# A change to a kernel

A Trainium2 kernel in Tile for eight cores. Each change is traced through the code before it is run; then its result is given, and at the end why.

## The inputs

From the reference program:

~~~python
D_MODEL = 1024
BATCH = 1
SEQ = 512
DEPTH = 1
HEAD_DIM = 64
ROT_DIM = HEAD_DIM // 4
ROPE_THETA = 500000.0
BLOCK = 128
A_Q_HEADS = 16
A_KV_HEADS = 4
A_WINDOW = 128
B_GROUPS = ((128, 1), (512, 4), (2048, 16))
B_NG = len(B_GROUPS)
B_HEADS_PER_GROUP = 4
B_HEADS = B_NG * B_HEADS_PER_GROUP
A_Q_W = A_Q_HEADS * HEAD_DIM
A_KV_W = A_KV_HEADS * HEAD_DIM
B_W = B_HEADS * HEAD_DIM
SPLITS = (A_Q_W, A_Q_W + A_KV_W, A_Q_W + 2 * A_KV_W, A_Q_W + 2 * A_KV_W + B_W, A_Q_W + 2 * A_KV_W + 2 * B_W)
IN_W = A_Q_W + 2 * A_KV_W + 3 * B_W
A_OUT_W = A_Q_W
B_OUT_W = B_HEADS_PER_GROUP * HEAD_DIM
N_BRANCH = 2
D_FF = ((8 * D_MODEL // 3 + 255) // 256) * 256
DN_ALPHA = (2 * DEPTH) ** 0.25
DN_BETA = (8 * DEPTH) ** -0.25
LN_EPS = 1e-5
NEG = -1e30
kernel_name = "hybrid_gated_window_dilated_encoder_layer"
_drawn_inputs = setup_float32
def setup_float32(seed: int = 0) -> dict:
    key = jax.random.key(0)
    ks = jax.random.split(key, 16)
    f32 = jnp.float32
    n = lambda k, shape, sc: jax.random.normal(k, shape, f32) * sc
    x = jax.random.normal(ks[0], (BATCH, SEQ, D_MODEL), f32)
    w_in = n(ks[1], (DEPTH, D_MODEL, IN_W), D_MODEL ** -0.5)
    col_scale = np.ones((IN_W,), np.float32)
    col_scale[SPLITS[1]:SPLITS[2]] = DN_BETA
    col_scale[SPLITS[4]:] = DN_BETA
    w_in = w_in * jnp.asarray(col_scale)
    a_sink = n(ks[2], (DEPTH, A_Q_HEADS), 0.5)
    w_gate = n(ks[3], (DEPTH, D_MODEL, N_BRANCH * D_MODEL), D_MODEL ** -0.5)
    b_gate = n(ks[4], (DEPTH, N_BRANCH * D_MODEL), 0.1)
    w_br_a = n(ks[5], (DEPTH, A_OUT_W, D_MODEL), A_OUT_W ** -0.5)
    w_br_b = n(ks[6], (DEPTH, B_OUT_W, D_MODEL), B_OUT_W ** -0.5)
    w_out = n(ks[7], (DEPTH, D_MODEL, D_MODEL), DN_BETA * D_MODEL ** -0.5)
    ln1_g = 1.0 + n(ks[8], (DEPTH, D_MODEL), 0.02)
    ln1_b = n(ks[9], (DEPTH, D_MODEL), 0.02)
    w_ff_gate = n(ks[10], (DEPTH, D_MODEL, D_FF), D_MODEL ** -0.5)
    w_ff_up = n(ks[11], (DEPTH, D_MODEL, D_FF), D_MODEL ** -0.5)
    w_ff_down = n(ks[12], (DEPTH, D_FF, D_MODEL), DN_BETA * D_FF ** -0.5)
    ln2_g = 1.0 + n(ks[13], (DEPTH, D_MODEL), 0.02)
    ln2_b = n(ks[14], (DEPTH, D_MODEL), 0.02)
    return {"x": x, "w_in": w_in, "a_sink": a_sink, "w_gate": w_gate, "b_gate": b_gate,
            "w_br_a": w_br_a, "w_br_b": w_br_b, "w_out": w_out, "ln1_g": ln1_g, "ln1_b": ln1_b,
            "w_ff_gate": w_ff_gate, "w_ff_up": w_ff_up, "w_ff_down": w_ff_down,
            "ln2_g": ln2_g, "ln2_b": ln2_b}
def setup_float32(seed=0):
    import zlib
    import numpy as np
    out = dict(_drawn_inputs(seed))
    spreads = {}
    factors = {'a_sink': 28.054,
     'w_gate': 5.626,
     'b_gate': 33.163,
     'w_br_a': 2.975,
     'w_br_b': 3.147,
     'ln1_g': 2.879,
     'ln1_b': 2.736,
     'ln2_g': 7.546,
     'ln2_b': 7.888}
    for name, (base, spread) in spreads.items():
        noise = np.random.default_rng([zlib.crc32(name.encode()), seed]).standard_normal(out[name].shape)
        drawn = base * np.exp(spread * noise) if base else spread * noise
        out[name] = __import__('jax').numpy.asarray(drawn.astype(out[name].dtype))
    for name, factor in factors.items():
        out[name] = (out[name] * factor).astype(out[name].dtype)
    return out
def setup_inputs():
    return {k: jnp.asarray(v).astype(jnp.bfloat16) for k, v in setup_float32(0).items()}
~~~

## The kernel

This version passes the check below. Parts that the changes do not touch are left out, as marked.

~~~python
import numpy as np
import ml_dtypes
import concourse.bass as bass
from concourse import mybir
BF = mybir.dt.bfloat16
F32 = mybir.dt.float32
AF = mybir.ActivationFunctionType
OP = mybir.AluOpType
AX = mybir.AxisListType
ALL = ("core_a", "core_b", "hbm")
GROUPS = [list(range(8))]
S, D = 512, 1024
ALPHA = 2.0 ** 0.25
EPS = 1e-5
NEG = -1e30
HC = ((0, 128), (256, 96), (128, 128))
ET = mybir.EngineType
ORDER = (
    "PQ RQ P1 RaQ TQ R1 P0 EQb Ra1 EQ Rc1 T1 P2 R0 Ea1 Ra0 Rc0 T0 Qa1 R2 Ea0 Ra2 Rc2 SA01 T2 Qa0 MA01 Ea2 XA01 "
    "SA10 NA01 Q0 MA10 DA01 XA10 ZA01 SA00 R4 VA01 Q1 NA10 Rc4 Ra4 DA10 MA00 ZA10 XA00 R5 T4 SA11 VA10 Ra5 g01 "
    "Rc5 E4 NA00 MA11 T5 n01 P3 DA00 E5 k01 XA11 SB0 R3 NA11 Rc3 Ra3 ZA00 DA11 T3 MB0 g00 VA00 Ea3 XB0 SA21 O0 "
    "MA21 ZA11 n00 SA20 NB0 XA21 k00 W0 SA30 MA20 g10 DB0 Gg0 NA21 VA11 XA20 DA21 NA20 Z0B0 MA30 n10 O1 DA20 "
    "V0B0 k10 Z1B0 SB1 W1 V1B0 XA30 ZA20 NA30 MB1 OB0 VA20 ZA21 SA31 WB0 VA21 g11 G0 DA30 XB1 MA31 gq0 O2 XA31 "
    "ZA30 NB1 YA0 n11 W2 DB1 TS k11 VA30 NA31 oB0 Gg1 DA31 Z1B1 Z0B1 t10 YB0 V1B1 V0B1 ZA31 OB1 t20 VA31 MX0 "
    "WB1 O3 m00 W3 WO0 G1 gq1 oB1 YA1 r_0 q_0 PM0 YB1 c10 t11 sq0 u_0 t21 ho0 MX1 hf0 HT0 m01 e00 WO1 Gb0 Ga0 "
    "r_1 FE00 q_1 PM1 FO00 c11 sq1 u_1 FO01 sl00 hf1 hm00 ho1 FO02 sl01 hm01 HT1 sl02 e01 hm02 Ga1 Gb1 "
)
ON_ACT = {"DA01", "DA11", "DB0", "E5", "W1", "W3", "WB0", "WB1", "m01"}
EA_DVE = {"Ea0", "Ea1"}
EV_DVE = {("A10", 0), ("A11", 0), ("A30", 0), ("B0", 1), ("B1", 1)}
def input_shard_spec():
    return {
        "w_gate": (None, None, ALL),
        "b_gate": (None, ALL),
        "w_ff_gate": (None, None, ALL),
        "w_ff_up": (None, None, ALL),
        "w_ff_down": (None, ALL, None),
    }
def _tables():
    bf = ml_dtypes.bfloat16
    half = 8
    inv = 500000.0 ** (-np.arange(half, dtype=np.float32) / half)
# ... lines 43 to 69 left out
def kernel(tc, ins, outs):
# ... lines 71 to 81 left out
    with tc.tile_pool(name="sb", bufs=1) as sb, tc.tile_pool(name="wk", bufs=4) as wk, \
# ... lines 83 to 85 left out
        cst = sb.tile([128, 384], BF, name="cst")
        ident = cst[:, 0:128]
        nc.sync.dma_start(out=ident, in_=d_cst[:, 0:128])
        xs = [sb.tile([128, 1024], BF, name=f"xs{i}") for i in range(4)]
        for i in range(4):
            nc.sync.dma_start(out=xs[i][:], in_=x[i * 128:(i + 1) * 128, :])
        wa = sb.tile([128, 8, 384], BF, name="wa")
        wo = sb.tile([128, 8, 448], BF, name="wo")
# ... lines 94 to 100 left out
        wg = sb.tile([128, 8, 256], BF, name="wg")
        nc.sync.dma_start(out=wg[:], in_=ins["w_gate"][0].rearrange("(j p) c -> p j c", p=128))
        bg = sb.tile([128, 256], BF, name="bg")
        nc.gpsimd.memset(bg[:], 0.0)
        nc.sync.dma_start(out=bg[0:1], in_=ins["b_gate"][:, :])
        mb = sb.tile([128, 2, 640], BF, name="mb")
        nc.sync.dma_start(out=mb[:], in_=d_mb[bass.ds(pid_s % 2, 1)].rearrange("o p (n c) -> p (o n) c", n=2))
        rn = sb.tile([128, 4, 32], F32, name="rn")
        nc.gpsimd.dma_start(out=rn[:], in_=d_rn[:, :].rearrange("p (n c) -> p n c", n=4))
        nc.gpsimd.dma_start(out=cst[:, 128:384], in_=d_cst[:, 128:384])
        ro = sb.tile([128, 2, 32], F32, name="ro")
        par_g = pid_g % 2
        nc.gpsimd.dma_start(out=ro[:], in_=d_ro[bass.ds(par_g, 1)].rearrange("o p (n c) -> p (o n) c", n=2))
        sink = sb.tile([128, 2], BF, name="sink")
        nc.gpsimd.dma_start(
            out=sink[:], in_=ins["a_sink"][0:1, bass.ds(pid_g * 2, 2)].broadcast_to([128, 2]))
        pair = sb.tile([128, 128], F32, name="pair")
        xr = sb.tile([128, 2, 256], BF, name="xr")
        lnp = {nm: sb.tile([128, 256], BF, name=nm) for nm in ("ln1_g", "ln1_b", "ln2_g", "ln2_b")}
        def load_rows():
            for p in range(2):
                nc.sync.dma_start(out=xr[:, p, :],
                                  in_=x[bass.ds(pid_s * 32 + 256 * p, 32), :].rearrange("t (c f) -> c t f", c=4))
            nc.sync.dma_start(out=pair[:], in_=d_pair[:, :])
            for nm, t in lnp.items():
                nc.sync.dma_start(out=t[:],
                                  in_=ins[nm][0:1, :].rearrange("o (c f) -> c o f", c=4).broadcast_to([4, 32, 256]))
        wbb = sb.tile([128, 4, 1024], BF, name="wbb")
        wba = [sb.tile([128, 4, 1024], BF, name=f"wba{i}") for i in range(2)]
# ... lines 130 to 132 left out
        warm = sb.tile([128, 512], BF, name="warm")
        nc.vector.memset(warm[:], 0.0)
        epst = sb.tile([128, 2], F32, name="epst")
        nc.vector.memset(epst[:, 0:1], 0.0)
        nc.vector.memset(epst[:, 1:2], EPS)
        mhalf = sb.tile([128, 1], F32, name="mhalf")
        nc.vector.memset(mhalf[:], -0.5)
        ones = sb.tile([128, 128], BF, name="ones")
        nc.vector.memset(ones[:], 0.0)
        nc.vector.memset(ones[0:1], 1.0)
        xT = sb.tile([128, 8, 512], BF, name="xT")
        stn = sb.tile([128, 4, 256], BF, name="stn")
        sto = sb.tile([128, 2, 512], BF, name="sto")
        vp = sb.tile([128, 4, 320], BF, name="vp")
        vpB = sb.tile([128, 2, 2, 128], BF, name="vpB")
# ... lines 148 to 151 left out
        qaT = sb.tile([128, 2, 512], BF, name="qaT")
        kT = sb.tile([128, 512], BF, name="kT")
        qb0T = sb.tile([128, 2, 128], BF, name="qb0T")
        qbT = sb.tile([128, 2, 2, 2, 128], BF, name="qbT")
        nc.vector.memset(qaT[64:128], 0.0)
        nc.gpsimd.memset(qbT[:], 0.0)
        kbT = sb.tile([128, 2, 128], BF, name="kbT")
        oo = [sb.tile([128, 8, 48], BF, name=f"oo{p}") for p in range(2)]
        rec = [sb.tile([128, 8, 48], BF, name=f"rec{p}") for p in range(2)]
        oBn = [sb.tile([128, 4, 32], BF, name=f"oBn{p}") for p in range(2)]
        gsb = sb.tile([128, 2, 2, 256], BF, name="gsb")
        gtmp = [sb.tile([32, 8, 256], BF, name=f"gtmp{p}") for p in range(2)]
        gq = sb.tile([128, 2, 2, 256], BF, name="gq")
        with tc.tile_pool(name="ps", bufs=2, space=bass.MemoryType.PSUM) as pp:
            NB = {"pj": 2, "S": 3, "PT": 2, "PO": 1}
            def bank(nm="pj", dt=F32, n=512):
                return pp.tile([128, 2048 // (4 if dt == F32 else 2)], dt, name=nm, bufs=NB[nm])
            def keep_warm(n, tag="PO"):
                ps = bank(tag)
                for _ in range(n):
                    nc.tensor.matmul(ps[:], lhsT=warm[:, 0:128], rhs=warm[:], start=True, stop=True)
            keep_warm(8)
            for i in range(4):
                pt = bank(("S", "PT", "S", "PT")[i], dt=BF)
                for k in range(8):
                    nc.tensor.transpose(pt[:, k * 128:(k + 1) * 128], xs[i][:, k * 128:(k + 1) * 128], ident)
                src = pt[:].rearrange("p (k t) -> p k t", k=8)
                dst = xT[:, :, i * 128:(i + 1) * 128]
                nc.vector.tensor_copy(dst[:, 0:4], src[:, 0:4])
                nc.scalar.copy(dst[:, 4:8], src[:, 4:8])
            gps, gth = {}, {}
            dum = wk.tile([128, 2], F32, name="dum")
            def op_g(p, q):
                ps = gps[p, q] = bank("PT")
                lw = xT[:, :, p * 256:(p + 1) * 256].rearrange("p k (m q) -> p k q m", q=2)
                for k in range(8):
                    nc.tensor.matmul(ps[:, 0:256], lhsT=lw[:, k, q], rhs=wg[:, k, :], start=(k == 0), stop=False)
                nc.tensor.matmul(ps[:, 0:256], lhsT=ones[:, :], rhs=bg[:, :], start=False, stop=True)
            def op_n(p, q):
                gth[p, q] = wk.tile([128, 256], F32, name="th", bufs=2)
                nc.scalar.activation(gth[p, q][:], gps[p, q][:, 0:256], AF.Tanh, scale=0.5)
            def op_k(p, q):
                nc.gpsimd.tensor_scalar(gsb[:, p, q], gth[p, q][:], 0.5, 0.5, op0=OP.mult, op1=OP.add)
            def send_g(p):
                with tc.collective(replica_groups=GROUPS, shared_outs=[gtmp[p][:]], sems=1, stream=f"g{p}") as cc:
                    inc = cc.remote_dma_broadcast_einops(gtmp[p][:], gsb[:, p], remote_sem=cc.sems[0],
                                                         rearrange="R (S a) q f -> S (a q) R f")
                    cc.wait_inc(cc.sems[0], inc, acquire=[gtmp[p][:]])
            def op_gq(p):
                for cq in range(4):
                    nc.vector.tensor_copy(gq[cq * 32:cq * 32 + 32, p],
                                          gtmp[p][:].rearrange("t (b c) f -> t c b f", b=2)[:, cq])
            rot = {}
            def rope(n, ps, nseg, tab):
                seg = ps[:, 0:nseg * 64].rearrange("p (s d) -> p s d", d=64)
                ta, tb = rot[n] = [wk.tile([128, 5, 16], F32, name=nm) for nm in ("ta", "tb")]
                bc = lambda a, b: tab[:, a:b].unsqueeze(1).broadcast_to([128, nseg, b - a])
                nc.vector.tensor_tensor(ta[:, 0:nseg], seg[:, :, 0:16], bc(0, 16), op=OP.mult)
                nc.vector.tensor_tensor(tb[:, 0:nseg, 0:8], seg[:, :, 8:16], bc(16, 24), op=OP.mult)
                nc.vector.tensor_tensor(tb[:, 0:nseg, 8:16], seg[:, :, 0:8], bc(24, 32), op=OP.mult)
            def op_Rc(n):
                ta, tb = rot[n]
                for sl, dv in nat_dests(n) if n < 4 else own_dests(n - 4):
                    nc.vector.tensor_tensor(dv[:, :, 0:16], ta[:, sl], tb[:, sl], op=OP.add)
            def rope_tail(ps, nseg, dests):
                seg = ps[:, 0:nseg * 64].rearrange("p (s d) -> p s d", d=64)
                for sl, dv in dests:
                    nc.scalar.copy(dv[:, :, 16:64], seg[:, sl, 16:64])
            wout = [sb.tile([128, 2, 1024], BF, name=f"wout{i}") for i in range(4)]
            def load_wout(i):
                nc.sync.dma_start(out=wout[i][:], in_=ins["w_out"][0][i * 256:(i + 1) * 256].rearrange("(j p) c -> p j c", p=128))
# ... lines 223 to 225 left out
            wgu = sb.tile([128, 8, 736], BF, name="wgu")
            wfd = sb.tile([128, 3, 1024], BF, name="wfd")
            def load_ff(p):
                if p == 0:
                    nc.gpsimd.tensor_copy(wout[3][0:1, 0, 0:2], oo[0][0:1, 7, 46:48])
                    load_wout(3)
                    load_rows()
                elif p == 1:
                    nc.gpsimd.tensor_copy(wgu[0:1, 0, 0:2], oo[1][0:1, 7, 46:48])
                    nc.sync.dma_start(out=wgu[:, :, 0:352], in_=ins["w_ff_gate"][0].rearrange("(j p) c -> p j c", p=128))
                    nc.sync.dma_start(out=wgu[:, :, 384:736], in_=ins["w_ff_up"][0].rearrange("(j p) c -> p j c", p=128))
                else:
                    nc.scalar.copy(wfd[0:1, 0, 0:2], rows[1].st[0:1, 0:2])
                    for hc, (o, m) in enumerate(HC):
                        nc.sync.dma_start(out=wfd[0:m, hc, :], in_=ins["w_ff_down"][0][o:o + m])
            pj, tr = {}, {}
            TR = "PO"
            def nat_dests(n):
                return [(slice(0, 2), stn[:, n, 128:256].rearrange("p (h d) -> p h d", d=64))]
            def own_dests(e):
                sv = sto[:, e].rearrange("p (s d) -> p s d", d=64)
                return [(slice(0, 2), sv[:, 1:3]), (slice(2, 5), sv[:, 5:8])]
            def op_PQ():
                ps = pj["q"] = bank()
                for n in range(4):
                    for k in range(8):
                        nc.tensor.matmul(ps[:, n * 128:n * 128 + 128], lhsT=xT[:, k, n * 128:(n + 1) * 128],
                                         rhs=wa[:, k, 0:128], start=(k == 0), stop=(k == 7), skip_group_check=True)
            def op_RQ():
                seg = pj["q"][:].rearrange("p (n s d) -> p n s d", n=4, d=64)
                ta = wk.tile([128, 4, 2, 16], F32, name="taq", bufs=1)
                tb = wk.tile([128, 4, 2, 16], F32, name="tbq", bufs=1)
                bc = lambda a, b: rn[:, :, a:b].unsqueeze(2).broadcast_to([128, 4, 2, b - a])
                nc.vector.tensor_tensor(ta[:], seg[:, :, :, 0:16], bc(0, 16), op=OP.mult)
                nc.vector.tensor_tensor(tb[:, :, :, 0:8], seg[:, :, :, 8:16], bc(16, 24), op=OP.mult)
                nc.vector.tensor_tensor(tb[:, :, :, 8:16], seg[:, :, :, 0:8], bc(24, 32), op=OP.mult)
                dq = stn[:, :, 0:128].rearrange("p n (s d) -> p n s d", d=64)
                nc.vector.tensor_tensor(dq[:, :, :, 0:16], ta[:], tb[:], op=OP.add)
            def op_RaQ():
                nc.scalar.copy(stn[:, :, 0:128].rearrange("p n (s d) -> p n s d", d=64)[:, :, :, 16:64],
                               pj["q"][:].rearrange("p (n s d) -> p n s d", n=4, d=64)[:, :, :, 16:64])
            def op_TQ():
                pt = tr["q"] = bank(TR, dt=BF)
                for n in range(4):
                    nc.tensor.transpose(pt[:, n * 128:(n + 1) * 128], stn[:, n, 0:128], ident)
            def op_EQ(h):
                cp(False, qaT[0:64, h], tr["q"][h * 64:h * 64 + 64, 0:512], 0.125)
            def op_P(n):
                ps = pj[n] = bank()
                for k in range(8):
                    nc.tensor.matmul(ps[:, 0:256], lhsT=xT[:, k, n * 128:(n + 1) * 128], rhs=wa[:, k, 128:384],
                                     start=(k == 0), stop=(k == 7))
            def op_R(n):
                if n < 4:
                    rope(n, pj[n], 2, rn[:, n])
                else:
                    rope(n, pj[n], 5, ro[:, n - 4])
            def op_Ra(n):
                if n < 4:
                    rope_tail(pj[n], 2, nat_dests(n))
                    nc.scalar.copy(vp[:, n, 64:320].rearrange("p (s d) -> p s d", d=128)[:, :, 0:64],
                                   pj[n][:, 128:256].rearrange("p (s d) -> p s d", d=64))
                else:
                    rope_tail(pj[n], 5, own_dests(n - 4))
                    nc.scalar.copy(vpB[:, n - 4, :, 0:64], pj[n][:, 320:448].rearrange("p (g d) -> p g d", d=64))
            def op_T(n):
                pt = tr[n] = bank(TR, dt=BF)
                if n < 4:
                    nc.tensor.transpose(pt[:, 0:128], stn[:, n, 128:256], ident)
                else:
                    for m in range(4):
                        nc.tensor.transpose(pt[:, m * 128:(m + 1) * 128], sto[:, n - 4, m * 128:(m + 1) * 128], ident)
            def op_E(n):
                act = f"E{n}" in ON_ACT
                e = n - 4
                for h in range(3):
                    dst = qb0T if h == 0 else qbT[:, h - 1, :, e]
                    cp(act, dst[:, :, e * 64:e * 64 + 64],
                       tr[n][:, h * 128:(h + 1) * 128].rearrange("p (q t) -> p q t", q=2), 0.125)
                cp(act, kbT[:, e], tr[n][:, 384:512])
            def op_Ea(n):
                cp(f"Ea{n}" not in EA_DVE, kT[:, n * 128:(n + 1) * 128], tr[n][:, 0:128])
            par = pid_p % 2
            xo = xT[:].rearrange("q k (v e p) -> q k p e v", e=2, p=2)
            def op_Qa(e):
                pj[4 + e] = bank()
                own_mm(e, 0, 192)
            def op_Q(e):
                own_mm(e, 192, 448)
            def own_mm(e, a, b):
                for k in range(8):
                    nc.tensor.matmul(pj[4 + e][:, a:b], rhs=wo[:, k, a:b], start=(k == 0), stop=(k == 7),
                                     lhsT=xo[:, k, bass.ds(par, 1), e, :].rearrange("q o v -> q (o v)"),
                                     skip_group_check=True)
            class Chain:
                t = None
                def __init__(self):
                    self.pt = {}
            def mk_a(b, h):
                c = Chain()
                lo, hi = max(b - 1, 0), min(b + 1, 3)
                c.nb, c.lo, c.b, c.h = hi - lo + 1, lo, b, h
                c.w = c.nb * 128
                c.kind, c.name = "A", f"A{b}{h}"
                def s():
                    ps = bank("S")
                    w = c.w
                    c.ps = [(ps, w + 1)]
                    nc.tensor.matmul(ps[:, 0:w], lhsT=qaT[:, h, b * 128:(b + 1) * 128],
                                     rhs=kT[:, lo * 128:(hi + 1) * 128], start=True, stop=False, skip_group_check=True)
                    if lo < b:
                        nc.tensor.matmul(ps[:, 0:128], lhsT=ident, rhs=cst[:, 128:256], start=False, stop=False,
                                         skip_group_check=True)
                    if hi > b:
                        nc.tensor.matmul(ps[:, w - 128:w], lhsT=ident, rhs=cst[:, 256:384], start=False, stop=False,
                                         skip_group_check=True)
                    nc.tensor.matmul(ps[:, w:w + 1], lhsT=ident, rhs=sink[:, h:h + 1], start=False, stop=True,
                                     skip_group_check=True)
                c.s = s
                return c
            def mk_b(p):
                c = Chain()
                c.p_, c.nb, c.kind, c.name = p, 5, "B", f"B{p}"
                def s():
                    p0, p1 = bank("S"), bank("S")
                    nc.tensor.matmul(p0[:, 0:384], lhsT=qb0T[:, p], rhs=kT[:, p * 128:p * 128 + 384], start=True,
                                     stop=False)
                    nc.tensor.matmul(p0[:, 0:384], lhsT=ident, rhs=mb[:, p, 0:384], start=False, stop=True)
                    nc.tensor.matmul(p1[:, 0:256], lhsT=ident, rhs=mb[:, p, 384:640], start=True, stop=False,
                                     skip_group_check=True)
                    for g in range(2):
                        for e in range(2):
                            nc.tensor.matmul(p1[:, g * 128:g * 128 + 128], lhsT=qbT[:, g, p, e], rhs=kbT[:, e],
                                             start=False, stop=(g == 1 and e == 1), skip_group_check=True)
                    c.ps = [(p0, 384), (p1, 256)]
                c.s = s
                return c
            def st_max(c):
                c.mx = wk.tile([128, 8], F32, name="mx", bufs=6)
                for i, (ps, w) in enumerate(c.ps):
                    nc.vector.tensor_reduce(c.mx[:, i:i + 1], ps[:, 0:w], axis=AX.X, op=OP.max, negate=True)
                if len(c.ps) == 2:
                    nc.vector.tensor_tensor(c.mx[:, 0:1], c.mx[:, 0:1], c.mx[:, 1:2], op=OP.min)
            def st_exp(c):
                c.p = wk.tile([128, 640], BF, name="pexp", bufs=4)
                o = 0
                for i, (ps, w) in enumerate(c.ps):
                    nc.scalar.activation(c.p[:, o:o + w], ps[:, 0:w], AF.Exp, bias=c.mx[:, 0:1],
                                         accum_out=c.mx[:, 2 + i:3 + i])
                    o += w
            def st_rec(c):
                if len(c.ps) == 2:
                    nc.vector.tensor_tensor(c.mx[:, 2:3], c.mx[:, 2:3], c.mx[:, 3:4], op=OP.add)
                nc.vector.reciprocal(c.mx[:, 4:5], c.mx[:, 2:3])
            def st_dg(c):
                c.dg = wk.tile([128, 128], BF, name="dg")
                cp("D" + c.name in ON_ACT, c.dg[:], ident, c.mx[:, 4:5])
            def st_pt(c, g):
                n = c.nb if c.kind == "A" else 3 - g
                pt = c.pt[g] = bank("PT")
                for m in range(n):
                    nc.tensor.matmul(pt[:, m * 128:(m + 1) * 128], lhsT=c.p[:, (3 * g + m) * 128:(3 * g + m + 1) * 128],
                                     rhs=c.dg[:], start=True, stop=True)
            def st_ev(c, g):
                if c.t is None:
                    c.t = wk.tile([128, 5, 128], BF, name="ptT", bufs=4)
                n = c.nb if c.kind == "A" else 3 - g
                sv = c.pt[g][:, 0:n * 128].rearrange("p (m q) -> p m q", q=128)
                if (c.name, g) in EV_DVE:
                    nc.vector.tensor_copy(c.t[:, 3 * g:3 * g + n], sv)
                else:
                    nc.scalar.copy(c.t[:, 3 * g:3 * g + n], sv)
            def st_pv(c, prev):
                po = c.po = bank("PO")
                if c.kind == "A":
                    for d in (prev, c):
                        for m in range(d.nb):
                            nc.tensor.matmul(po[:, 0:128], lhsT=vp[:, d.lo + m, 64 - 64 * d.h:192 - 64 * d.h],
                                             rhs=d.t[:, m], start=(d.h == 0 and m == 0),
                                             stop=(d.h == 1 and m == d.nb - 1))
                else:
                    for m in range(3):
                        nc.tensor.matmul(po[:, 0:128], lhsT=vp[:, c.p_ + m, 192:320], rhs=c.t[:, m], start=(m == 0),
                                         stop=False, skip_group_check=True)
                    for g in range(2):
                        for e in range(2):
                            nc.tensor.matmul(po[:, e * 64:e * 64 + 64], lhsT=vpB[:, e, g],
                                             rhs=c.t[:, 3 + g, e * 64:e * 64 + 64], start=False, stop=(g == 1),
                                             skip_group_check=True)
            def cp(act, out, in_, scale=None):
                if act:
                    nc.scalar.activation(out, in_, AF.Copy, scale=1.0 if scale is None else scale)
                elif scale is None:
                    nc.vector.tensor_copy(out, in_)
                else:
                    nc.vector.tensor_scalar(out, in_, scale, None, op0=OP.mult)
            def st_oe(c, act):
                if c.kind == "A":
                    p, g = c.b // 2, c.b % 2
                    cp(act, oo[p][:, g * 4:g * 4 + 4, 0:32], c.po[:, 0:128].rearrange("p (s t) -> p s t", t=32))
                else:
                    cp(act, oo[c.p_][:, :, 32:48].rearrange("d s (v e) -> d s e v", e=2),
                       c.po[:, 0:128].rearrange("d (e s v) -> d s e v", e=2, s=8))
            def send_o(p):
                with tc.collective(replica_groups=GROUPS, shared_outs=[rec[p][:]], sems=1, stream=f"o{p}") as cc:
                    inc = cc.remote_dma_broadcast_einops(rec[p][:], oo[p][:], remote_sem=cc.sems[0],
                                                         rearrange="R p S t -> S p R t")
                    cc.wait_inc(cc.sems[0], inc, acquire=[rec[p][:]])
            hmine = [[sb.tile([128, 4, 32], BF, name=f"hmine{p}{h}") for h in range(2)] for p in range(2)]
            hall = [[sb.tile([128, 8, 4, 32], BF, name=f"hall{p}{h}") for h in range(2)] for p in range(2)]
            h1f = sb.tile([128, 2, 256], F32, name="h1f")
            class Row:
                pass
            def rn_r(c, res, y):
                c.st = wk.tile([128, 8], F32, name="st")
                c.r = wk.tile([128, 256], F32, name="lnr", bufs=2)
                nc.vector.scalar_tensor_tensor(c.r[:], res, ALPHA, y, op0=OP.mult, op1=OP.add, accum_out=c.st[:, 0:1])
            def rn_sq(c):
                sq = wk.tile([128, 256], F32, name="lnsq", bufs=2)
                nc.scalar.activation(sq[:], c.r[:], AF.Square, accum_out=c.st[:, 1:2])
            def rn_pm(c, pm):
                c.pm = pm
                parts = [c.st, c.st2] if hasattr(c, "st2") else [c.st]
                for i, st in enumerate(parts):
                    nc.tensor.matmul(pm[:, 0:2], lhsT=pair[:], rhs=st[:, 0:2], start=(i == 0),
                                     stop=(i == len(parts) - 1))
            def rn_c1(c):
                nc.vector.tensor_tensor(c.st[:, 2:4], c.pm[:, 0:2], epst[:], op=OP.add)
                nc.vector.scalar_tensor_tensor(c.st[:, 4:5], c.st[:, 2:3], c.st[:, 2:3], c.st[:, 3:4], op0=OP.mult,
                                               op1=OP.subtract, reverse1=True)
            def rn_rstd(c):
                nc.gpsimd.tensor_tensor(c.st[:, 6:7], c.st[:, 4:5], mhalf[:], op=OP.pow)
            def rn_u(c, g):
                c.u = wk.tile([128, 256], F32, name="lnu", bufs=2)
                nc.vector.scalar_tensor_tensor(c.u[:], c.r[:], c.st[:, 2:3], g[:], op0=OP.subtract, op1=OP.mult)
            def rn_sum(c, res, y):
                rn_r(c, res, y)
                rn_sq(c)
            def rn_stat(c, pm, g):
                rn_pm(c, pm)
                rn_c1(c)
                rn_rstd(c)
                rn_u(c, g)
            def rn_out(c, b, o):
                nc.vector.scalar_tensor_tensor(o, c.u[:], c.st[:, 6:7], b[:], op0=OP.mult, op1=OP.add)
            rows = [Row(), Row()]
            def op_oB(p, c):
                nc.vector.tensor_copy(oBn[p][:].rearrange("d j (i q) -> d j i q", q=2),
                                      rec[p][:, :, 32:48].rearrange("d (j q) i -> d j i q", q=2))
            def op_YA(p, c):
                c.ya = bank()
                for k in range(8):
                    for cq in range(4):
                        nc.tensor.matmul(c.ya[cq * 32:cq * 32 + 32, 0:256], lhsT=rec[p][:, k, 0:32],
                                         rhs=wba[k // 4][:, k % 4, cq * 256:(cq + 1) * 256],
                                         start=(k == 0), stop=(k == 7), tile_position=(0, cq * 32))
            def op_YB(p, c):
                c.yb = bank()
                for k in range(4):
                    for cq in range(4):
                        nc.tensor.matmul(c.yb[cq * 32:cq * 32 + 32, 0:256], lhsT=oBn[p][:, k, :],
                                         rhs=wbb[:, k, cq * 256:(cq + 1) * 256], start=(k == 0), stop=(k == 3),
                                         tile_position=(0, cq * 32))
            def op_t1(p, c):
                c.t1 = wk.tile([128, 256], BF, name="t1", bufs=2)
                nc.vector.tensor_tensor(c.t1[:], gq[:, p, 0], c.ya[:, 0:256], op=OP.mult)
            def op_t2(p, c):
                c.t2 = wk.tile([128, 256], BF, name="t2", bufs=2)
                nc.vector.tensor_tensor(c.t2[:], gq[:, p, 1], c.yb[:, 0:256], op=OP.mult)
            def op_MX(p, c):
                c.mx = bank("PT")
                c.mT = wk.tile([128, 2, 4, 32], BF, name="mT", bufs=2)
                for t, s0, s1 in ((c.t1, True, False), (c.t2, False, True)):
                    for h in range(2):
                        nc.tensor.matmul(c.mx[:, h * 128:(h + 1) * 128], lhsT=t[:, h * 128:(h + 1) * 128], rhs=ident,
                                         start=s0 and h == 0, stop=s1, skip_group_check=True)
            def op_m0(p, c):
                cp(f"m0{p}" in ON_ACT, c.mT[:], c.mx[:, 0:256].rearrange("p (k h t) -> p k h t", k=2, h=4))
            def op_WO(p, c):
                c.py = bank("S")
                for k in range(8):
                    for cq in range(4):
                        nc.tensor.matmul(c.py[cq * 32:cq * 32 + 32, 0:256], lhsT=c.mT[:, k % 2, k // 2, :],
                                         rhs=wout[k // 2][:, k % 2, cq * 256:(cq + 1) * 256],
                                         start=(k == 0), stop=(k == 7), tile_position=(0, cq * 32))
            def op_r_(p, c):
                rn_r(c, xr[:, p], c.py[:, 0:256])
            def op_q_(p, c):
                rn_sq(c)
                if p == 1:
                    nc.scalar.copy(wgu[:, :, 352:384], wgu[:, :, 704:736])
                    load_ff(2)
            def op_PM(p, c):
                rn_pm(c, bank("S"))
            def op_c1(p, c):
                rn_c1(c)
            def op_sq(p, c):
                rn_rstd(c)
            def op_u_(p, c):
                rn_u(c, lnp["ln1_g"])
            def op_ho(p, c):
                c.h1b = wk.tile([128, 256], BF, name="h1b", bufs=2)
                rn_out(c, lnp["ln1_b"], c.h1b[:])
            def op_HT(p, c):
                c.ht = bank("S", dt=BF)
                for h in range(2):
                    nc.tensor.transpose(c.ht[:, h * 128:(h + 1) * 128], c.h1b[:, h * 128:(h + 1) * 128], ident)
            def op_e0(p, c):
                for h in range(2):
                    nc.vector.tensor_copy(hmine[p][h][:], c.ht[:, h * 128:h * 128 + 128].rearrange("p (k t) -> p k t", k=4))
# ... lines 536 to 538 left out
            def send_h(p, h):
                with tc.collective(replica_groups=GROUPS, shared_outs=[hall[p][h][:]], sems=1, stream=f"h{p}{h}") as cc:
                    inc = cc.remote_dma_broadcast_einops(hall[p][h][:], hmine[p][h][:], remote_sem=cc.sems[0],
                                                         repeat="R p c t -> S p R c t")
                    cc.wait_inc(cc.sems[0], inc, acquire=[hall[p][h][:]])
            hid = [sb.tile([128, 3, 256], BF, name=f"hid{p}") for p in range(2)]
            pf = [sb.tile([128, 2, 1024], BF, name=f"pf{p}") for p in range(2)]
            rs = [sb.tile([128, 8, 256], BF, name=f"rs{p}") for p in range(2)]
            ot = [sb.tile([128, 256], BF, name=f"ot{p}") for p in range(2)]
            oall = [[sb.tile([128, 8, 256], BF, name=f"oall{p}{i}") for i in range(2)] for p in range(2)]
            acc, sgt = {}, {}
            def ff1_mm(p, hc, hs):
                o, m = HC[hc]
                if hs[0] == 0:
                    acc[p, hc] = (bank("S"), bank())
                for i, ps in enumerate(acc[p, hc]):
                    for h in hs:
                        for k in range(4):
                            flags = dict(start=(h == 0 and k == 0), stop=(h == 1 and k == 3))
                            if i == 0 or m == 128:
                                f = o + 384 * i
                                nc.tensor.matmul(ps[:, 0:256], lhsT=wgu[:, 2 * k + h, f:f + 128],
                                                 rhs=hall[p][h][:, :, k, :], **flags)
                            else:
                                for t in range(2):
                                    nc.tensor.matmul(ps[t * 64:t * 64 + 64, 0:128], lhsT=wgu[:, 2 * k + h, 640:704],
                                                     rhs=hall[p][h][:, 4 * t:4 * t + 4, k, :],
                                                     tile_position=(0, t * 64), **flags)
            def ff1_sl(p, hc):
                m = HC[hc][1]
                sgt[p, hc] = wk.tile([128, 256], BF, name="sg", bufs=2)
                nc.scalar.activation(sgt[p, hc][0:m], acc[p, hc][0][0:m, 0:256], AF.Silu)
            def ff1_hm(p, hc):
                sg, (x_, y) = sgt[p, hc], acc[p, hc]
                if HC[hc][1] == 128:
                    nc.vector.tensor_tensor(hid[p][:, hc], sg[:], y[:, 0:256], op=OP.mult)
                    return
                for t in range(2):
                    nc.vector.tensor_tensor(hid[p][0:64, hc, t * 128:t * 128 + 128], sg[0:64, t * 128:t * 128 + 128],
                                            y[t * 64:t * 64 + 64, 0:128], op=OP.mult)
                nc.vector.tensor_tensor(hid[p][64:96, hc], sg[64:96], x_[96:128, 0:256], op=OP.mult)
            def ff1(p, hc):
                ff1_mm(p, hc, (0, 1))
                ff1_sl(p, hc)
                ff1_hm(p, hc)
            def ff2(p, nh):
                pss = [bank(("PT", "S")[nh]) for _ in range(2)]
                for hc, (o, m) in enumerate(HC):
                    lw = hid[p][0:m, hc].rearrange("p (m q) -> p q m", q=2)
                    for q in range(2):
                        nc.tensor.matmul(pss[q][:], lhsT=lw[:, q], rhs=wfd[0:m, hc, nh * 512:(nh + 1) * 512],
                                         start=(hc == 0), stop=(hc == 2))
                nc.vector.tensor_copy(pf[p][:, 0, nh * 512:(nh + 1) * 512], pss[0][:])
                nc.scalar.copy(pf[p][:, 1, nh * 512:(nh + 1) * 512], pss[1][:])
            def ff2q(p, cq, tag):
                for q in range(2):
                    ps = bank(tag)
                    for hc, (o, m) in enumerate(HC):
                        lw = hid[p][0:m, hc].rearrange("p (m q) -> p q m", q=2)
                        nc.tensor.matmul(ps[:, 0:256], lhsT=lw[:, q], rhs=wfd[0:m, hc, cq * 256:(cq + 1) * 256],
                                         start=(hc == 0), stop=(hc == 2))
                    (nc.vector.tensor_copy, nc.scalar.copy)[q](pf[p][:, q, cq * 256:(cq + 1) * 256], ps[:, 0:256])
            def send_f(p):
                with tc.collective(replica_groups=GROUPS, shared_outs=[rs[p][:]], sems=1, stream=f"r{p}") as cc:
                    inc = 0
                    for cq in range(4):
                        inc += cc.remote_dma_broadcast_einops(
                            rs[p][cq * 32:cq * 32 + 32], pf[p][:, :, cq * 256:(cq + 1) * 256], remote_sem=cc.sems[0],
                            rearrange="R (S a) q f -> S (a q) R f")
                    cc.wait_inc(cc.sems[0], inc, acquire=[rs[p][:]])
            def ln2_sum(p):
                c = rows2[p]
                c.st = wk.tile([128, 8], F32, name="st")
                c.st2 = wk.tile([128, 2], F32, name="st2")
                c.r = wk.tile([128, 256], F32, name="lnr", bufs=2)
                sq = wk.tile([128, 256], F32, name="lnsq", bufs=2)
                for h, st in enumerate((c.st, c.st2)):
                    hv = slice(h * 128, h * 128 + 128)
                    ps = bank(("S", "pj")[h])
                    for r_ in range(8):
                        nc.tensor.matmul(ps[:, 0:128], lhsT=ident, rhs=rs[p][:, r_, hv], start=(r_ == 0),
                                         stop=(r_ == 7))
                    nc.vector.scalar_tensor_tensor(c.r[:, hv], h1f[:, p, hv], ALPHA, ps[:, 0:128], op0=OP.mult,
                                                   op1=OP.add, accum_out=st[:, 0:1])
                    nc.scalar.activation(sq[:, hv], c.r[:, hv], AF.Square, accum_out=st[:, 1:2])
            rows2 = [Row(), Row()]
            ysum = sb.tile([128, 256], F32, name="ysum")
            def ln2_part(p, a, b):
                nc.vector.tensor_reduce(ysum[:, a:b], rs[p][:, :, a:b].rearrange("p r c -> p c r"), axis=AX.X, op=OP.add)
            def ln2_out(p, c):
                rn_out(c, lnp["ln2_b"], ot[p][:])
                for i in range(2):
                    hv = slice(i * 64, i * 64 + 64)
                    with tc.collective(replica_groups=GROUPS, shared_outs=[oall[p][i][hv]], sems=1,
                                       stream=f"f{p}{i}") as cc:
                        inc = cc.remote_dma_broadcast_einops(oall[p][i][hv], ot[p][hv], remote_sem=cc.sems[0],
                                                             repeat="R p f -> S p R f")
                        cc.wait_inc(cc.sems[0], inc, acquire=[oall[p][i][hv]])
            def store(p):
                for cq in range(4):
                    eng = nc.sync if cq % 2 == 0 or p == 0 else nc.scalar
                    eng.dma_start(
                        out=out[256 * p:256 * p + 256, cq * 256:(cq + 1) * 256].rearrange("(r l) f -> l r f", r=8),
                        in_=oall[p][cq // 2][cq * 32:cq * 32 + 32])
            ch = {c.name: c for c in [mk_a(b, h) for b in range(4) for h in range(2)] + [mk_b(e) for e in range(2)]}
            for o in ORDER.split():
                if o[:2] in F3:
                    p = int(o[2])
                    F3[o[:2]](p, rows[p])
                elif o[:2] in ("FE", "FO"):
                    p, hc = int(o[2]), int(o[3])
                    ff1_mm(p, hc, (0,) if o[1] == "E" else (1,) if hc == 0 else (0, 1))
                elif o[:2] == "sl":
                    ff1_sl(int(o[2]), int(o[3]))
                elif o[:2] == "hm":
                    ff1_hm(int(o[2]), int(o[3]))
                elif o[:2] == "hf":
                    rn_out(rows[int(o[2])], lnp["ln1_b"], h1f[:, int(o[2])])
                elif o[:2] in ("Ga", "Gb"):
                    send_h(int(o[2]), "ab".index(o[1]))
                elif o[:2] == "Gg":
                    send_g(int(o[2]))
                elif o[:2] == "gq":
                    op_gq(int(o[2]))
                elif o[0] in "gnk":
                    {"g": op_g, "n": op_n, "k": op_k}[o[0]](int(o[1]), int(o[2]))
                elif o[0] == "G":
                    send_o(int(o[1]))
                    load_ff(int(o[1]))
                elif o[:2] == "EQ":
                    op_EQ(len(o) - 2)
                elif o[-1] == "Q":
                    {"PQ": op_PQ, "RQ": op_RQ, "RaQ": op_RaQ, "TQ": op_TQ}[o]()
                elif o == "TS":
                    nc.scalar.activation(dum[:], epst[:], AF.Silu)
                elif o[0] == "K":
                    keep_warm(int(o[2:]), "pj" if o[1] == "j" else "PO")
                elif o[1:] in ch and o[0] != "O" and o[0] != "W":
                    c = ch[o[1:]]
                    {"S": lambda c: c.s(), "M": st_max, "X": st_exp, "N": st_rec, "D": st_dg,
                     "Z": lambda c: st_pt(c, 0), "V": lambda c: st_ev(c, 0)}[o[0]](c)
                elif o[0] in "ZV":
                    (st_pt if o[0] == "Z" else st_ev)(ch[o[2:]], int(o[1]))
                elif o[0] in "OW":
                    c = ch[o[1:]] if o[1] == "B" else ch[f"A{o[1]}1"]
                    if o[0] == "O":
                        st_pv(c, None if c.kind == "B" else ch[f"A{o[1]}0"])
                    else:
                        st_oe(c, o in ON_ACT)
                else:
                    n = int(o[-1])
                    {"P": op_P, "Q": op_Q, "Qa": op_Qa, "R": op_R, "Rc": op_Rc, "Ra": op_Ra, "T": op_T, "E": op_E, "Ea": op_Ea}[o[:-1]](n)
            c0, c1 = rows2
            ff2(0, 0)
            ff2(0, 1)
            send_f(0)
            ff1(1, 0)
            ln2_part(0, 0, 128)
            ff1(1, 1)
            ln2_part(0, 128, 256)
            ff1(1, 2)
            rn_sum(c0, h1f[:, 0], ysum[:])
            ff2(1, 0)
            rn_pm(c0, bank("PO"))
            rn_c1(c0)
            rn_rstd(c0)
            ff2q(1, 2, "S")
            rn_u(c0, lnp["ln2_g"])
            ff2q(1, 3, "pj")
            send_f(1)
            ln2_out(0, c0)
            keep_warm(4)
            ln2_sum(1)
            rn_stat(c1, bank("PO"), lnp["ln2_g"])
            ln2_out(1, c1)
            store(0)
            store(1)
~~~

## The check

Each version is built for the chip and then run in the instruction-level simulator with its race detector on. The run must end, and the outputs must be finite and agree with the reference within bounds. A version can fail by a data race, a semaphore race, a deadlock, NaN or inf, wrong values, a read of memory that it has not written, or a refusal by the build. The simulator fills memory that was never written with NaN and refuses most reads of bytes that still belong to an earlier tile. Tile gives a tile its slot at its first write; tiles of one tag take their slots in the order in which the code first writes them, while other ready work may be reordered; a deadlock over slots is found when the kernel is built. The race detector takes semaphore waits and drains, with what follows from them, as order. Queue order serves between TensorE's matmuls and transposes, except in the row-tile case below; on another engine it does not order a compute instruction's write after an earlier compute instruction's read, whatever the distance. It also counts as data races, when nothing orders them, two engines on one PSUM bank and 32-partition quadrant, reads included; two matmuls from different row tiles of one tiling mode into one bank and quadrant; and two Pool instructions in which different Q7 cores both read or both write the same 16 partitions, the cores being counted from each operand's start partition. A wait on an engine's compute instruction covers its earlier compute instructions. Most reads of SBUF or PSUM bytes last written under another tensor's name are refused, padding included.

## Change 1, to the kernel above

~~~diff
--- before.py
+++ after.py
@@ -16,18 +16,19 @@
 HC = ((0, 128), (256, 96), (128, 128))
 ET = mybir.EngineType
 ORDER = (
-    "PQ RQ P1 RaQ TQ R1 P0 EQb Ra1 EQ Rc1 T1 P2 R0 Ea1 Ra0 Rc0 T0 Qa1 R2 Ea0 Ra2 Rc2 SA01 T2 Qa0 MA01 Ea2 XA01 "
-    "SA10 NA01 Q0 MA10 DA01 XA10 ZA01 SA00 R4 VA01 Q1 NA10 Rc4 Ra4 DA10 MA00 ZA10 XA00 R5 T4 SA11 VA10 Ra5 g01 "
-    "Rc5 E4 NA00 MA11 T5 n01 P3 DA00 E5 k01 XA11 SB0 R3 NA11 Rc3 Ra3 ZA00 DA11 T3 MB0 g00 VA00 Ea3 XB0 SA21 O0 "
-    "MA21 ZA11 n00 SA20 NB0 XA21 k00 W0 SA30 MA20 g10 DB0 Gg0 NA21 VA11 XA20 DA21 NA20 Z0B0 MA30 n10 O1 DA20 "
-    "V0B0 k10 Z1B0 SB1 W1 V1B0 XA30 ZA20 NA30 MB1 OB0 VA20 ZA21 SA31 WB0 VA21 g11 G0 DA30 XB1 MA31 gq0 O2 XA31 "
-    "ZA30 NB1 YA0 n11 W2 DB1 TS k11 VA30 NA31 oB0 Gg1 DA31 Z1B1 Z0B1 t10 YB0 V1B1 V0B1 ZA31 OB1 t20 VA31 MX0 "
-    "WB1 O3 m00 W3 WO0 G1 gq1 oB1 YA1 r_0 q_0 PM0 YB1 c10 t11 sq0 u_0 t21 ho0 MX1 hf0 HT0 m01 e00 WO1 Gb0 Ga0 "
-    "r_1 FE00 q_1 PM1 FO00 c11 sq1 u_1 FO01 sl00 hf1 hm00 ho1 FO02 sl01 hm01 HT1 sl02 e01 hm02 Ga1 Gb1 "
+    "PQ RQ P0 RaQ U0 TQ R0 P1 EQ Ra0 U1 EQb Rc0 P2 R1 T0 Rc1 Ra1 U2 Ea0 T1 Qa1 R2 Ea1 Ra2 Rc2 SA01 T2 Qa0 MA01 "
+    "Ea2 XA01 SA11 NA01 Q1 MA11 DA01 XA11 ZA01 SA10 R5 VA01 Q0 NA11 MA10 Ra5 DA11 XA10 Rc5 ZA11 R4 T5 VA11 "
+    "SA00 NA10 E5 P3 DA10 Ra4 Rc4 ZA10 U3 MA00 VA10 T4 XA00 R3 g01 E4 NA00 Rc3 DA00 j01 Ra3 SB0 n01 SC0 k01 "
+    "MB0 O1 MC0 ZA00 g00 W1 VA00 XB0 T3 j00 Ea3 O0 n00 SB1 NB0 W0 k00 SC1 DB0 MB1 Z1B0 Gg0 Z0B0 V1B0 SA21 MC1 "
+    "V0B0 g11 MA21 XB1 OB0 j11 WB0 NB1 SA20 XA21 G0 SA31 DB1 g10 MA20 n11 k11 gq0 Z1B1 XA20 j10 V1B1 YA0 NA21 "
+    "oB0 n10 MA31 DA21 k10 NA20 XA31 DA20 Gg1 Z0B1 NA31 t10 YB0 DA31 V0B1 ZA31 SA30 t20 VA31 OB1 MA30 MX0 WB1 "
+    "ZA20 XA30 m00 VA20 NA30 WO0 DA30 TS gq1 ZA30 ZA21 r_0 VA30 VA21 q_0 O3 PM0 W3 c10 O2 sq0 u_0 W2 G1 ho0 "
+    "hf0 HT0 e00 YA1 oB1 Gb0 Ga0 YB1 t11 FE00 t21 MX1 FO00 m01 WO1 sl00 hm00 FO01 r_1 q_1 PM1 FO02 sl01 c11 "
+    "hm01 sq1 u_1 ho1 hf1 sl02 HT1 e01 hm02 Ga1 Gb1 "
 )
-ON_ACT = {"DA01", "DA11", "DB0", "E5", "W1", "W3", "WB0", "WB1", "m01"}
-EA_DVE = {"Ea0", "Ea1"}
-EV_DVE = {("A10", 0), ("A11", 0), ("A30", 0), ("B0", 1), ("B1", 1)}
+ON_ACT = {"DA10", "DA21", "DA31", "E4", "W0", "W1", "W2", "W3", "WB0"}
+EA_DVE = {"Ea0", "Ea1", "Ea3"}
+EV_DVE = {("A00", 0), ("A21", 0)}
 def input_shard_spec():
     return {
         "w_gate": (None, None, ALL),
@@ -181,12 +182,18 @@
                 nc.scalar.copy(dst[:, 4:8], src[:, 4:8])
             gps, gth = {}, {}
             dum = wk.tile([128, 2], F32, name="dum")
+            def gate_mm(p, q, ks):
+                lw = xT[:, :, p * 256:(p + 1) * 256].rearrange("p k (m q) -> p k q m", q=2)
+                for k in ks:
+                    nc.tensor.matmul(gps[p, q][:, 0:256], lhsT=lw[:, k, q], rhs=wg[:, k, :], start=(k == 0), stop=False,
+                                     skip_group_check=True)
             def op_g(p, q):
-                ps = gps[p, q] = bank("PT")
-                lw = xT[:, :, p * 256:(p + 1) * 256].rearrange("p k (m q) -> p k q m", q=2)
-                for k in range(8):
-                    nc.tensor.matmul(ps[:, 0:256], lhsT=lw[:, k, q], rhs=wg[:, k, :], start=(k == 0), stop=False)
-                nc.tensor.matmul(ps[:, 0:256], lhsT=ones[:, :], rhs=bg[:, :], start=False, stop=True)
+                gps[p, q] = bank("PT")
+                gate_mm(p, q, range(4))
+            def op_j(p, q):
+                gate_mm(p, q, range(4, 8))
+                nc.tensor.matmul(gps[p, q][:, 0:256], lhsT=ones[:, :], rhs=bg[:, :], start=False, stop=True,
+                                 skip_group_check=True)
             def op_n(p, q):
                 gth[p, q] = wk.tile([128, 256], F32, name="th", bufs=2)
                 nc.scalar.activation(gth[p, q][:], gps[p, q][:, 0:256], AF.Tanh, scale=0.5)
@@ -271,10 +278,14 @@
             def op_EQ(h):
                 cp(False, qaT[0:64, h], tr["q"][h * 64:h * 64 + 64, 0:512], 0.125)
             def op_P(n):
-                ps = pj[n] = bank()
-                for k in range(8):
-                    nc.tensor.matmul(ps[:, 0:256], lhsT=xT[:, k, n * 128:(n + 1) * 128], rhs=wa[:, k, 128:384],
-                                     start=(k == 0), stop=(k == 7))
+                pj[n] = bank()
+                nat_mm(n, range(4))
+            def op_U(n):
+                nat_mm(n, range(4, 8))
+            def nat_mm(n, ks):
+                for k in ks:
+                    nc.tensor.matmul(pj[n][:, 0:256], lhsT=xT[:, k, n * 128:(n + 1) * 128], rhs=wa[:, k, 128:384],
+                                     start=(k == 0), stop=(k == 7), skip_group_check=True)
             def op_R(n):
                 if n < 4:
                     rope(n, pj[n], 2, rn[:, n])
@@ -347,25 +358,31 @@
                 c = Chain()
                 c.p_, c.nb, c.kind, c.name = p, 5, "B", f"B{p}"
                 def s():
-                    p0, p1 = bank("S"), bank("S")
+                    p0 = bank("S")
+                    c.ps = [(p0, 384)]
                     nc.tensor.matmul(p0[:, 0:384], lhsT=qb0T[:, p], rhs=kT[:, p * 128:p * 128 + 384], start=True,
                                      stop=False)
                     nc.tensor.matmul(p0[:, 0:384], lhsT=ident, rhs=mb[:, p, 0:384], start=False, stop=True)
+                def s2():
+                    p1 = bank("S")
                     nc.tensor.matmul(p1[:, 0:256], lhsT=ident, rhs=mb[:, p, 384:640], start=True, stop=False,
                                      skip_group_check=True)
                     for g in range(2):
                         for e in range(2):
                             nc.tensor.matmul(p1[:, g * 128:g * 128 + 128], lhsT=qbT[:, g, p, e], rhs=kbT[:, e],
                                              start=False, stop=(g == 1 and e == 1), skip_group_check=True)
-                    c.ps = [(p0, 384), (p1, 256)]
-                c.s = s
+                    c.ps.append((p1, 256))
+                c.s, c.s2 = s, s2
                 return c
             def st_max(c):
                 c.mx = wk.tile([128, 8], F32, name="mx", bufs=6)
-                for i, (ps, w) in enumerate(c.ps):
-                    nc.vector.tensor_reduce(c.mx[:, i:i + 1], ps[:, 0:w], axis=AX.X, op=OP.max, negate=True)
-                if len(c.ps) == 2:
-                    nc.vector.tensor_tensor(c.mx[:, 0:1], c.mx[:, 0:1], c.mx[:, 1:2], op=OP.min)
+                part_max(c, 0)
+            def part_max(c, i):
+                ps, w = c.ps[i]
+                nc.vector.tensor_reduce(c.mx[:, i:i + 1], ps[:, 0:w], axis=AX.X, op=OP.max, negate=True)
+            def st_max2(c):
+                part_max(c, 1)
+                nc.vector.tensor_tensor(c.mx[:, 0:1], c.mx[:, 0:1], c.mx[:, 1:2], op=OP.min)
             def st_exp(c):
                 c.p = wk.tile([128, 640], BF, name="pexp", bufs=4)
                 o = 0
@@ -513,7 +530,6 @@
             def op_q_(p, c):
                 rn_sq(c)
                 if p == 1:
-                    nc.scalar.copy(wgu[:, :, 352:384], wgu[:, :, 704:736])
                     load_ff(2)
             def op_PM(p, c):
                 rn_pm(c, bank("S"))
@@ -648,6 +664,8 @@
                 elif o[:2] in ("FE", "FO"):
                     p, hc = int(o[2]), int(o[3])
                     ff1_mm(p, hc, (0,) if o[1] == "E" else (1,) if hc == 0 else (0, 1))
+                    if o == "FE00":
+                        nc.scalar.copy(wgu[:, :, 352:384], wgu[:, :, 704:736])
                 elif o[:2] == "sl":
                     ff1_sl(int(o[2]), int(o[3]))
                 elif o[:2] == "hm":
@@ -660,8 +678,11 @@
                     send_g(int(o[2]))
                 elif o[:2] == "gq":
                     op_gq(int(o[2]))
-                elif o[0] in "gnk":
-                    {"g": op_g, "n": op_n, "k": op_k}[o[0]](int(o[1]), int(o[2]))
+                elif o[:2] in ("SC", "MC"):
+                    c = ch["B" + o[2]]
+                    c.s2() if o[0] == "S" else st_max2(c)
+                elif o[0] in "gjnk":
+                    {"g": op_g, "j": op_j, "n": op_n, "k": op_k}[o[0]](int(o[1]), int(o[2]))
                 elif o[0] == "G":
                     send_o(int(o[1]))
                     load_ff(int(o[1]))
@@ -687,7 +708,7 @@
                         st_oe(c, o in ON_ACT)
                 else:
                     n = int(o[-1])
-                    {"P": op_P, "Q": op_Q, "Qa": op_Qa, "R": op_R, "Rc": op_Rc, "Ra": op_Ra, "T": op_T, "E": op_E, "Ea": op_Ea}[o[:-1]](n)
+                    {"P": op_P, "U": op_U, "Q": op_Q, "Qa": op_Qa, "R": op_R, "Rc": op_Rc, "Ra": op_Ra, "T": op_T, "E": op_E, "Ea": op_Ea}[o[:-1]](n)
             c0, c1 = rows2
             ff2(0, 0)
             ff2(0, 1)
~~~

### Trace

1. The hunks in order.
   - ORDER: new issue order, with U, j, SC and MC added.
   - ON_ACT, EA_DVE, EV_DVE: engine choice for some copies.
   - op_g is split into op_g (k 0–3) and op_j (k 4–7 plus bias), tag PT.
   - op_P is split into op_P and op_U, tag pj.
   - mk_b: `s` and `s2`, one S bank each. st_max is split into part_max and st_max2 (mx columns 0 and 1).
   - op_q_: the wgu copy of columns 704:736 to 352:384 is removed; the same copy is placed after FE00.
   - Dispatch: branches for SC/MC, j and U.

2. Dispatch. "SC0" and "MC0" reach `o[:2] in ("SC", "MC")` before `o[1:] in ch`. "j01" reaches `o[0] in "gjnk"`. "U0" reaches the last dictionary with o[:-1]="U". F3's definition is left out; the F3-style names in ORDER have not changed form, and none of the new prefixes resembles them. Is any token lost? Counting gives four g/j/n/k sets, P and U 0–3, R/Rc/Ra for 0–5, T 0–5, E4, E5, Ea0–3, eight A chains with S,M,X,N,D,Z,V, both B chains with SB,SC,MB,MC,X,N,D,Z0,Z1,V0,V1, and O/W for 0–3, B0, B1. Both row sequences run from YA to e0. Nothing is missing.

3. Are the halves complete before they are read? P0 … U0 precedes R0 and Ra0; U1 precedes R1; "U2 Ea0 T1 Qa1 R2"; "U3 … R3". For gates, j01 precedes n01, j00 n00, j11 n11, j10 n10. `start=(k == 0)` is set only in the first half. The PSUM page of the Trainium skill says that `first_mm` clears the bits of the whole 2 KiB bank on the written quadrants. A second start in the same bank between the halves would lose the sum, but each half pair owns its own tile, which is a whole bank, and the matmuls issued between them write other banks. The sums survive.

4. Slots of pj (2). First writes: Q, 0, 1, 2, 5 (Qa1), 4 (Qa0), 3, YA0, YB0, YA1, YB1, FE00's up bank, FO01, FO02. Each needs the tile two earlier freed. P1 needs RQ, RaQ: both earlier. P2 needs R0, Ra0: earlier. Qa1 needs R1, Ra1: earlier. Qa0 needs R2, Ra2: earlier. P3 needs R5, Ra5: earlier. YA0 needs R4, Ra4; YB0 needs R3, Ra3; YA1 needs t10; YB1 t20; FE00 t11; FO01 t21; FO02 hm00. Every releasing token stands before its allocator.

5. Slots of S (3): A01, A11, A10, A00, B0p0, B0p1, B1p0, B1p1, A21, A20, A31, A30, py0, PM0, HT0, FE00, py1, FO01, PM1, FO02, HT1. Could the split B pair lock the tag? SC0 takes A10's bank (XA10 earlier). SB1 needs XA00; SC1 needs XB0, which itself follows MC0 and SC0. SA21 needs XB0; SA20 and SA31 need XB1, which is before both. SA30 needs XA21; WO0 XA20; PM0 XA31; HT0 XA30; FE00 r_0; WO1 c10; FO01 e00; PM1 sl00; FO02 r_1; HT1 c11. All precede, so there is no cycle here.

6. Slots of PT (2): A01, A11, A10, g01, A00, g00, Z1B0, Z0B0, g11, g10, Z1B1, Z0B1, A31, MX0, A20, A30, A21, MX1. g01 needs VA11; ZA00 VA10; g00 n01; Z1B0 VA00; Z0B0 n00; g11 V1B0; g10 V0B0; Z1B1 n11; Z0B1 V1B1; ZA31 n10; MX0 V0B1; ZA20 VA31; ZA30 m00; ZA21 VA20; MX1 VA30. A bank held from g to n spans the j token, and j needs no slot. PO (1): TQ, T0, T1, T2, T5, T4, O1, T3, O0, OB0, OB1, O3, O2. Releases are EQ and EQb, Ea0, Ea1, Ea2, E5, E4, W1, Ea3, W0, WB0, WB1, W3, all standing before the next one. Afterwards bank("PO") in rn_pm needs W2, also earlier.

7. SBUF tags.
   - ptT (4) is written in the order A01, A11, A10, A00, B0, B1, A31, A20, A30, A21. The fifth needs A10's and A11's reader, O1, which stands before V1B0. The sixth needs O1 too, the seventh and eighth O0, the ninth OB0, the tenth OB1 (before VA21).
   - pexp (4): XB0 needs ZA01, XB1 ZA11, XA21 ZA10, XA20 ZA00, XA31 both ZB0, XA30 both ZB1. All earlier.
   - dg (4): DA31 needs Z0B0 and Z1B0, DA30 needs Z0B1 and Z1B1; held.
   - mx (6): seventh A21 after DA01, and A30 after DA00.
   - th (2): n11 after k01, n10 after k00. ta/tb (4): R4 after Rc0, R3 after Rc1.
   No slot cycle is found.

8. Data before read. SA01 reads kT 0:256: Ea0, Ea1 earlier. SA11 reads 0:384: Ea2 earlier. SB0 needs qb0T for both e: E5 and E4 earlier; SC0's kbT and qbT come from the same two. SB1 and SA21 read to column 512: Ea3 earlier. O1 reads vp 0–2: Ra0–Ra2. O0 has t of A01 and A00. OB1 needs vp 1–3 and vpB: Ra3, Ra4, Ra5 earlier. T5 reads all of sto[:,1], whose segments 0, 3 and 4 are written by neither Ra5 nor Rc5; their writer would lie in left-out lines before these ops, and the change leaves that alone.

9. mk_b and the maximum. `c.ps = [(p0, 384)]` in s; s2 appends p1. MB0 takes index 0, after SB0. MC0 stands after SC0, reads index 1 and folds column 1 into column 0. XB0 follows MC0, so len(c.ps)==2 and bias holds the full minimum. For B1: SB1, SC1, MB1, MC1, XB1. NB sums both accumulators. Values are unchanged.

10. The moved wgu copy. Does any matmul read 352:384 too early? FE00 and FO00 read f=0:128 and 384:512. FO01 reads 256:384 for i=0, and 640:704 for i=1. FO01 stands after FE00, hence after the copy in code. The source 704:736 is filled by load_ff(1) at G1, earlier than FE00. Keeping the copy in q_1 would have been late, since q_1 now follows FO01. Padded columns are thereby written under wgu's own name. Tile sees a read after a write and waits.

11. load_ff(2) at q_1 reads rows[1].st 0:2, written by r_1 and rn_sq just before; wfd is first used by ff2 after the loop. G0 follows W0, W1, WB0; G1 follows W3, W2, WB1, so each sent oo is complete. Gg0 follows k01 and k00; Gg1 k11 and k10. gq0 precedes t10, gq1 t11. The collectives keep the sequence Gg0, G0, Gg1, G1, Gb0, Ga0, Ga1, Gb1, each with its own semaphore and stream, so no new semaphore pairing arises.

12. Operands. E5, DA01, DB0, m01 and WB1 move to VectorE. WB1 becomes a `tensor_copy` from PSUM fp32 with pattern d, s 8, e 2, v 8 into SBUF bf16; that is a partition dim and three free dims, with one PSUM input, 128 partitions from 0. op_RQ already has four-dimensional VectorE operands. E4, W0, W2, DA10, DA21, DA31 move to ScalarE: Copy with constant scale or a [128,1] fp32 pointer scale, which the ScalarE page allows. PSUM may be read by either engine. Does a bank shared by two engines stay ordered? R and Ra on one pj bank use the same tile, and Tile serializes same-bank pairs of two engines within a tensor; MB/MC read different tiles.

13. Weighing. No token precedes its producer, no tag cycles, and no operand is illegal. The riskiest new access is FO01's read of wgu 352:384, closed by `if o == "FE00": nc.scalar.copy(...)`, which stands before FO01. What remains open is only the builder's scheduling and the left-out lines. The forecast is that the version will pass.

Verdict before the run: it passes the check (chance of passing: 92 in 100).

### Result

The version passed the check.

## Why change 1 passed

A near version read memory that it had not written, or went out of bounds:

~~~text
concourse.bass_interp.WorkerFailure: Worker process crashed during simulation: 1 (exit code 1), 2 (exit code 1), 3 (exit code 1), 4 (exit code 1), 5 (exit code 1), 6 (exit code 1), 7 (exit code 1), 8 (exit code 1)
Worker 1 raised RuntimeError: Attempt to read data for sbuf tensor wgu_258 (id: 57) accessed memory that's partially uninitialized
(The other workers' errors are in this exception's `raised`, and on stderr.)
~~~

From that version to this one:

~~~diff
--- before.py
+++ after.py
@@ -531,5 +531,4 @@
                 rn_sq(c)
                 if p == 1:
-                    nc.scalar.copy(wgu[:, :, 352:384], wgu[:, :, 704:736])
                     load_ff(2)
             def op_PM(p, c):
@@ -666,4 +665,6 @@
                     p, hc = int(o[2]), int(o[3])
                     ff1_mm(p, hc, (0,) if o[1] == "E" else (1,) if hc == 0 else (0, 1))
+                    if o == "FE00":
+                        nc.scalar.copy(wgu[:, :, 352:384], wgu[:, :, 704:736])
                 elif o[:2] == "sl":
                     ff1_sl(int(o[2]), int(o[3]))
~~~

It holds because the copy that fills `wgu` columns 352:384 was moved ahead of its first reader. `load_ff(1)` loads only `wgu[:, :, 0:352]` and `wgu[:, :, 384:736]`. `FO01` has `HC[1]` = (256, 96), so its first accumulator reads `wgu[:, 2 * k + h, f:f + 128]` with f = 256, that is 256:384, gap included.

In the kernel before the change the copy stood in `op_q_` and ORDER had `q_1` before `FO01`. The new ORDER has `FO01 r_1 q_1`. With the copy still in `op_q_`, as in the near version, `FO01` reads 32 columns that nothing has written. Its message fits: "sbuf tensor wgu_258 ... partially uninitialized". It names neither the instruction nor the columns, but in the printed code `FO01` is the only token that reads any of 352:384 before `q_1`, and moving the copy is the only difference between the two versions. The rule, from the check's text and the message, is that for most reads the bytes must be written, under the tensor's own name, before they are read. Here that comes down to code order, because Tile makes a write placed later in the code wait for the earlier read.

Here `if o == "FE00":` places the copy after `FE00` and before `FO01`. `FE00` and `FO00` read only 0:128 and 384:512, so neither needs it. The source 704:736 comes from `load_ff(1)` at `G1`, earlier. The rest of the reorder keeps each producer and slot release ahead of its user.

On a chip. No chip run of this version is shown, and a pass in the simulator leaves that open.

The trace in hindsight. Step 10 decided it, and also said that leaving the copy in `q_1` "would have been late", which the near version's run confirms. Step 10's "Padded columns are thereby written" is false: 352:384 receive the last 32 up-projection columns, and `ff1_hm` uses their product through `x_[96:128, 0:256]`. Step 12's "E5, DA01, DB0, m01 and WB1 move to VectorE" is short: DA11 leaves ON_ACT too, so six of those names move; the step also passes over Ea3 and the EV_DVE changes. Step 2 rested on the left-out F3, and step 8 on left-out writers for segments 0, 3 and 4 of `sto`; the pass settles both for the simulator. The orders of first writes listed in steps 4 to 7 recount correctly.

To carry over. When an issue order is rewritten, look for writes hidden inside other tokens, such as a copy that fills a gap left by two loads, and check that each still precedes the first read spanning that gap.
